# A change to a kernel

A Trainium2 kernel in raw Bass. Each change is traced through the code before it is run; then its result is given, and at the end why.

## The inputs

From the reference program:

~~~python
D_MODEL = 1024
BATCH = 1
SEQ = 1024
DEPTH = 1
CHUNK = 64
HEAD_DIM = 64
RWKV_WIDTH = D_MODEL // 2
ATT_WIDTH = D_MODEL - RWKV_WIDTH
MIX_WIDTH = RWKV_WIDTH + ATT_WIDTH
RWKV_HEADS = RWKV_WIDTH // HEAD_DIM
ATT_HEADS = ATT_WIDTH // HEAD_DIM
KV_HEADS = 2
GROUP = ATT_HEADS // KV_HEADS
KV_WIDTH = KV_HEADS * HEAD_DIM
WINDOW = 128
WINDOW_CHUNKS = WINDOW // CHUNK
DECAY_LORA = 32
ICLR_LORA = 32
VALUE_LORA = 32
GATE_LORA = 96
D_FF = 2816
CONV_WIDTH = 3
N_ATT_COLS = ATT_WIDTH + 2 * KV_WIDTH
N_RWKV_COLS0 = 3 * RWKV_WIDTH + DECAY_LORA + ICLR_LORA + GATE_LORA
N_RWKV_COLS = N_RWKV_COLS0 + VALUE_LORA
N_IN0 = N_ATT_COLS + N_RWKV_COLS0
N_IN = N_ATT_COLS + N_RWKV_COLS
RMS_EPS = 1e-6
LNX_EPS = 64e-5
NEG_INF = -1e30
kernel_name = "hybrid_rwkv7_swa_sink_convffn_adaln"
~~~

The reference program's inputs, by name, type and shape:

~~~text
x: float32 [1, 1024, 1024]
c: float32 [1, 1024]
ada_w: float32 [1, 1024, 6144]
ada_b: float32 [1, 6144]
norm_mix_g: float32 [1, 1024]
norm_ffn_g: float32 [1, 1024]
w_in0: float32 [1024, 2464]
w_in: float32 [0, 1024, 2496]
shift_mu0: float32 [1696]
shift_mu: float32 [0, 1728]
rwkv_w0: float32 [1, 512]
rwkv_w_up: float32 [1, 32, 512]
rwkv_a0: float32 [1, 512]
rwkv_a_up: float32 [1, 32, 512]
rwkv_v0: float32 [0, 512]
rwkv_v_up: float32 [0, 32, 512]
rwkv_g_up: float32 [1, 96, 512]
rwkv_k_k: float32 [1, 512]
rwkv_k_a: float32 [1, 512]
rwkv_r_k: float32 [1, 8, 64]
rwkv_lnx_g: float32 [1, 512]
rwkv_lnx_b: float32 [1, 512]
attn_q_gain: float32 [1, 64]
attn_k_gain: float32 [1, 64]
attn_sinks: float32 [1, 8]
w_out: float32 [1, 1024, 1024]
ffn_w_up: float32 [1, 1024, 5632]
ffn_conv_w: float32 [1, 3, 5632]
ffn_conv_b: float32 [1, 5632]
ffn_w_down: float32 [1, 2816, 1024]
~~~

## The kernel

This version passes the check below. Parts that the changes do not touch are left out, as marked.

~~~python
import math
from contextlib import ExitStack
import numpy as np
import concourse.bass as bass
from concourse import mybir
F32 = mybir.dt.float32
F32R = mybir.dt.float32r
ALU = mybir.AluOpType
ACT = mybir.ActivationFunctionType
AX_X = mybir.AxisListType.X
P = 128
D = 1024
S = 1024
KT = D // P
HALF = 512
CH = 64
HD = 64
RW = 512
NJ = RW // P
FF = 2816
NF = FF // P
NIN = 20
NADA = 48
NATT = 6
# ... lines 25 to 28 left out
DL, IL, GL = 32, 32, 96
NCP = HALF // P
NLEV = 5
NQ = 2 * NCP
# ... lines 33 to 45 left out
def constants():
# ... lines 47 to 56 left out
    reset = np.tile((np.arange(HALF) % CH != 0)[None, :], (P, 1))
    return np.concatenate([m.astype(np.float32) for m in mats] + [reset.astype(np.float32)], axis=1)
def build(nc, xT, condc, condb, adaw0, adaw, vecs, consts, win, loraw, jvecs, wout, wup, wdown, outT):
    with ExitStack() as ctx:
        sems = {}
        def sem(name):
            if name not in sems:
                sems[name] = ctx.enter_context(nc.semaphore(name))
            return sems[name]
        def wait(eng, name, n):
            eng.wait_ge(sem(name), n + AHEAD.get(name.rstrip("0123456789"), 0))
        def at(name, kb, shape, dt=F32):
            return nc.alloc_sbuf_tensor_at(name, shape, dt, offset=int(kb * 1024))
        projD = nc.dram_tensor("projD", (NIN - NATT, P, S), F32, kind="Internal").ap()
        mixD = nc.dram_tensor("mixD", (KT, P, S), F32, kind="Internal").ap()
        x1D = nc.dram_tensor("x1D", (KT, P, S), F32, kind="Internal").ap()
# ... lines 73 to 75 left out
        jv = at("jv", A0 + 2.5, [P, NJ * J_N])
# ... lines 77 to 87 left out
        HI = at("HI", B, [P, KT, S], F32R)
        LO = at("LO", B + 32, [P, KT, S], F32R)
        X = at("X", B + 64, [P, KT, S])
# ... lines 91 to 93 left out
        sqt = at("sqt", B + 120, [P, 2, S])
        rstd = at("rstd", B + 128, [P, S])
        sqa = at("sqa", B + 132, [P, S])
        adas = at("adas", B + 160, [P, 2, 1024])
        pr = at("pr", B + 136, [P, 2, S])
        mst = at("mst", B + 96, [P, 2, S])
        xin = at("xin", B + 104, [P, 2, S])
        actb = at("actb", B + 64, [P, NF, S])
        gu = at("gu", B + 152, [P, 2, S])
        actH = [at(f"actH{k}", A0 + 13 + 4 * k, [P, S], F32R) for k in range(NF)]
        actL = [at(f"actL{k}", B + 64 + 4 * k, [P, S], F32R) for k in range(NF)]
# ... lines 105 to 108 left out
        x1in = at("x1in", A0 + 8.5, [P, S])
        o = [B]
        def alloc(name, shape):
            words = 1
            for n in shape[1:]:
                words *= n
            t = at(name, o[0], shape)
            o[0] += words * 4 / 1024.0
# ... lines 117 to 124 stand in the diff
        pb = alloc("pb", [P, 8 * 65])
        ar = alloc("ar", [P, NCP, 2, P])
        bk = alloc("bk", [P, NCP, 2, P])
        nat = [alloc(f"nat{i}", [P, NCP, 4, P]) for i in range(2)]
        am = [alloc(f"am{i}", [P, NQ, 4, P]) for i in range(2)]
        ark = [alloc(f"ark{i}", [P, 2, NCP, P]) for i in range(2)]
        wd_ = [alloc(f"wd{i}", [P, NCP, 3, P]) for i in range(2)]
        rtz = [alloc(f"rtz{i}", [P, NCP, P])  for i in range(2)]
        g1 = [alloc(f"g1{i}", [P, HALF]) for i in range(2)]
        g2 = [alloc(f"g2{i}", [P, HALF]) for i in range(2)]
        pend = [alloc(f"pend{i}", [P, 8]) for i in range(2)]
        Xi = alloc("Xi", [P, NQ, P])
        XiT = alloc("XiT", [P, NQ, P])
        T1 = alloc("T1", [P, NQ, P])
        sh = alloc("sh", [P, 9, P])
        us = alloc("us", [P, NCP, P])
        assert o[0] <= A0 + 206, o[0]
        o[0] = B + 64
        aqkv = alloc("aqkv", [P, NATT, CH + S])
        asq = alloc("asq", [P, 2, HALF])
        assert o[0] <= B + 96
        o[0] = B + 144
        asd = alloc("asd", [P, 2, HALF])
        stg = alloc("stg", [P, 2, 512])
        sb_s = alloc("sb_s", [P, 2, 4, P])
        pe_ = alloc("pe_", [P, 2, 4, P])
        pt = alloc("pt", [P, 2, 4, P])
        vn = alloc("vn", [P, 2, P])
        sm = alloc("sm", [P, 2, 5, 4])
        negc = alloc("negc", [P, P])
        assert o[0] <= B + 168.5
        ps = ctx.enter_context(nc.psum_tensor("ps", [P, 8, HALF], F32))
# ... lines 157 to 164 left out
        def _(sp):
# ... lines 166 to 193 left out
            def in_proj(i, ada=False, store=False, last=False):
                for p in range(2):
# ... lines 196 to 202 left out
                    if store:
                        wait(sp, "evac", i * 2 + 1 + p)
                        sp.dma_start(projD[i * 2 + p - NATT], pr[:, p, :]).then_inc(sem(f"proj_out{p}"), 16)
            with sp.Fori(0, 3) as i:
                in_proj(i, ada=True)
            in_proj(3, ada=True, store=True)
            with sp.Fori(4, 9) as i:
                in_proj(i, store=True)
# ... lines 211 to 243 stand in the diff
                    wait(sp, "mix_lo_odd" if p else "mix_lo", i)
                    sp.dma_start(mst[:, p, :], mixD[i * 2 + p]).then_inc(sem(f"mix_in{p}"), 16)
            def out_proj(i, last):
# ... lines 247 to 249 left out
                for p in range(2):
# ... lines 251 to 255 left out
                    sp.dma_start(x1D[i * 2 + p], X[:, bass.ds(i * 2 + p, 1), :].rearrange("p a s -> p (a s)") ).then_inc(sem("x1_store"), 16)
            with sp.Fori(0, KT // 2 - 1) as i:
# ... lines 258 to 265 left out
            with sp.Fori(0, NF - 1) as f:
# ... lines 267 to 270 left out
            with sp.Fori(0, KT - 1) as d:
# ... lines 272 to 282 left out
        def _(act):
# ... lines 284 to 341 left out
            def attn_tile(i, p):
                t = i * 2 + p
                wait(act, "tile_mm", t + 1)
                act.activation(aqkv[:, t, CH:], two(2 * p), ACT.Copy).then_inc(sem("evac"), 1)
                split_hi(p, i * 16 + 32, t + 1)
                for hf in range(2):
                    wait(act, "qn_mm", t * 2 + hf - 1)
                    wait(act, "evac", t + 1)
                    act.activation(asq[:, hf, :], aqkv[:, t, CH + hf * HALF:CH + (hf + 1) * HALF], ACT.Square).then_inc(sem("qsq"), 1)
            def rwkv_tile(i, p):
                wait(act, "tile_mm", i * 2 + p + 1)
                wait(act, f"proj_out{p}", (i - 3) * 16)
                act.activation(pr[:, p, :], two(2 * p), ACT.Copy, scale=omu[:, bass.ds(i * 2 + p, 1)]).then_inc(sem("unmixed"), 1)
# ... lines 355 to 368 left out
            with act.Fori(4, NIN // 2) as i:
# ... lines 370 to 376 left out
            for c in (12, 14):
                exps(c, 0)
# ... lines 379 to 385 stand in the diff
            h = half
            def sigmoids(it, j):
                wait(act, "lora_mm", it * 3 + 1)
                act.activation(h["sg"], ps[:, 7, :], ACT.Sigmoid, bias=jv[:, bass.ds(j * J_N + J_W0, 1)]).then_inc(sem("lora_ev"), 1)
# ... lines 390 to 399 stand in the diff
                act.activation(pb[:, :].rearrange("p (c t) -> p c t", t=65)[:, :, 1:65],
                               h["cs"].rearrange("p (c t) -> p c t", t=CH), ACT.Exp, scale=-DEC).then_inc(sem("pexp"), 1)
# ... lines 402 to 410 left out
                wait(act, "u_mm", it * 8 + c + 1)
                act.activation(us[r, cp, :], ps[r, 4, 0:P], ACT.Copy).then_inc(sem("u"), 1)
# ... lines 413 to 431 stand in the diff
                    if not first:
                        u_evac(it - 1, 1 - par, 2 * lev)
                        u_evac(it - 1, 1 - par, 2 * lev + 1)
                    if not last:
                        if lev == 0:
                            gate_and_squares(it + 1)
                        if lev == 1:
                            decays(it + 1)
                            kk_norm(it + 1)
                if not first:
                    for cp in range(NCP):
                        y_evac(it - 1, cp)
                for cp in range(NCP):
# ... lines 445 to 467 stand in the diff
                    wait(act, f"mix_in{p}", i * 16 + 16)
                    act.activation(HI[:, i * 2 + p, :], mst[:, p, :], ACT.Copy).then_inc(sem("mix_hi"), 1)
# ... lines 470 to 483 left out
            def up(f, more):
                for p in range(2):
# ... lines 486 to 488 left out
                    act.activation(gu[:, p, :], two(2 * p + 4 * up.par), ACT.Identity,
                                   bias=vec[:, bass.ds(c + 3, 1)], scale=vec[:, bass.ds(c + 2, 1)]).then_inc(sem("conv0"), 1)
# ... lines 491 to 497 left out
            with act.Fori(0, NF // 2 - 1) as i:
# ... lines 499 to 510 left out
            with act.Fori(1, KT) as d:
# ... lines 512 to 514 left out
        def _(dve):
            def lo_row(n, t):
                wait(dve, "h_hi", n * KT + t + 1)
                dve.scalar_tensor_tensor(out=LO[:, t, :], in0=X[:, t, :], scalar=mod[:, 24 * n + t:24 * n + t + 1],
                                         in1=HI[:, t, :].bitcast(F32), op0=ALU.add, op1=ALU.subtract).then_inc(sem("h_lo"), 1)
# ... lines 520 to 524 left out
            def add_squares(t, p):
                wait(dve, "sq", t + 1)
                wait(dve, "sq_sum", t)
                dve.tensor_tensor(sqa[:, :], sqa[:, :], sqt[:, p, :], ALU.add).then_inc(sem("sq_sum"), 1)
            dve.memset(sqa[:, :], 0.0).then_inc(sem("sq_zero"), 1)
            wait(dve, "vec_in", 16)
            dve.tensor_scalar(omu[:, :], vec[:, V_MU:V_MU + NIN], -1.0, 1.0, ALU.mult, ALU.add).then_inc(sem("omu"), 1)
            dve.tensor_scalar(sbias[:, :], vec[:, V_ADAB + KT:V_ADAB + 2 * KT], 1.0, None, ALU.add).then_inc(sem("sbias"), 1)
# ... lines 533 to 535 left out
            def ada(n, s, nth):
                wait(dve, f"ada_in{s}", nth)
                wait(dve, "ada_used", n)
                dve.scalar_tensor_tensor(out=junk[:, :], in0=adat[:, s, :], scalar=1.0, in1=cond[:, :], op0=ALU.mult,
                                         op1=ALU.mult, accum_out=mod[:, bass.ds(n + KT, 1)]).then_inc(sem("ada_used"), 1)
            wait(dve, "sbias", 1)
            wait(dve, "cond", 1)
            for t in range(KT):
                ada(t, t % 4, t // 4 * 16 + 16)
                wait(dve, "ada_used", t + 1)
                dve.scalar_tensor_tensor(out=modA[:, t:t + 1], in0=mod[:, KT + t:KT + t + 1], scalar=sbias[:, t:t + 1],
                                         in1=vec[:, V_GMIX + t:V_GMIX + t + 1], op0=ALU.add, op1=ALU.mult).then_inc(sem("modA"), 1)
                wait(dve, "ada_mm", t + 1)
                dve.tensor_tensor(mod[:, t:t + 1], ps[:, 6 + t % 2, 0:1], vec[:, V_ADAB + t:V_ADAB + t + 1], ALU.add).then_inc(sem("shift"), 1)
# ... lines 550 to 562 left out
            def mix(i, p):
                wait(dve, "unmixed", i * 2 + p + 1 - NATT)
                dve.scalar_tensor_tensor(out=pr[:, p, 1:S], in0=two(2 * p)[:, 0:S - 1],
                                         scalar=vec[:, bass.ds(V_MU + i * 2 + p, 1)], in1=pr[:, p, 1:S],
                                         op0=ALU.mult, op1=ALU.add).then_inc(sem("evac"), 1)
# ... lines 568 to 571 left out
            def softmax_in(c, e):
                wait(dve, "s_ev", c + 1)
                if isinstance(c, int) and c == 0:
                    dve.memset(sb_s[:, e, :, 0:CH], NEG).then_inc(sem("s_first"), 1)
# ... lines 576 to 593 left out
            def probs(c, e):
                wait(dve, "p_exp", c * 4 + 4)
                wait(dve, "sink_exp", c + 1)
                dve.tensor_tensor(sm[:, e, 3, :], sm[:, e, 3, :], sm[:, e, 4, :], ALU.add).then_inc(sem("den"), 1)
# ... lines 598 to 601 left out
            def o_evac(c):
                wait(dve, "o_mm", c + 1)
                dve.tensor_copy(aqkv[:, 0:4, bass.ds(c * CH + CH, CH)], ps[:, 7, 256:512].rearrange("p (a b) -> p a b", b=CH)).then_inc(sem("o_ev"), 1)
# ... lines 605 to 608 left out
            dve.memset(aqkv[:, 4, 0:CH], 0.0).then_inc(sem("pads"), 1)
            dve.memset(aqkv[:, 5, 0:CH], 0.0).then_inc(sem("pads"), 1)
            head_norm(0)
            with dve.Fori(1, 3) as i:
# ... lines 613 to 628 left out
            with dve.Fori(5, NIN // 2) as i:
# ... lines 630 to 635 left out
                o_evac(c + 1)
            wait(dve, "ada_used", NADA - KT)
            dve.tensor_tensor(mod[:, 16:48], mod[:, 16:48], vec[:, V_ADAB + 16:V_ADAB + 48], ALU.add).then_inc(sem("mod"), 1)
# ... lines 639 to 649 stand in the diff
                return m.unsqueeze(1).to_broadcast([P, n, P])
# ... lines 651 to 660 stand in the diff
                wait(dve, "lora_ev", it * 3 + 1)
                dve.tensor_tensor_scan(h["cs"], cm(C_RST, 4), h["sg"], 0.0, ALU.mult, ALU.add).then_inc(sem("cs"), 1)
            def k_scaled(it, j, hf):
# ... lines 664 to 666 left out
                dve.tensor_scalar(omka[:, :], jcol(j, J_KA), -1.0, 1.0, ALU.mult, ALU.add).then_inc(sem("km_parts"), 1)
                wait(dve, "km_parts", it * 3 + 1)
                dve.tensor_scalar(h["km"], h["aa"], jcol(j, J_KA), omka[:, 0:1], ALU.mult, ALU.add).then_inc(sem("km_parts"), 1)
# ... lines 670 to 682 left out
            def keep(it, j, par):
                wait(dve, "lora_ev", it * 3 + 3)
                wait(dve, "bon", it + 1)
                dve.tensor_scalar(g1[par][:, :], h["gg"], jcol(j, J_G), None, ALU.mult).then_inc(sem("kept"), 1)
                dve.scalar_tensor_tensor(out=g2[par][:, :], in0=h["bon"], scalar=jcol(j, J_B), in1=h["gg"], op0=ALU.add, op1=ALU.mult).then_inc(sem("kept"), 1)
                dve.tensor_copy(pend[par][:, :], pb[:, :].rearrange("p (c t) -> p c t", t=65)[:, :, 64]).then_inc(sem("kept"), 1)
            def state(it, par, c):
                wait(dve, "s_mm", it * 8 + c + 1)
                for hh in range(2):
                    d = slice(64 * hh, 64 * hh + 64)
                    dve.scalar_tensor_tensor(out=sh[d, c + 1, d], in0=sh[d, c, d], scalar=pend[par][d, c:c + 1],
                                             in1=ps[d, 5, d], op0=ALU.mult, op1=ALU.add).then_inc(sem("s"), 1)
                wait(dve, "s", it * 16 + 2 * c + 2)
            def first_state(it, par):
                wait(dve, "kept", it * 3 + 3)
                wait(dve, "y_mm", it * NCP)
                if par == 0:
                    dve.memset(sh[:, 0, :], 0.0).then_inc(sem("s0"), 1)
                else:
                    dve.tensor_copy(sh[:, 0, :], sh[:, 8, :]).then_inc(sem("s0"), 1)
                wait(dve, "s0", it + 1)
            def output(it):
                wait(dve, "sd", it + 1)
                wait(dve, "y_out", it * 16)
                dve.tensor_tensor(h["yo"], h["yc"], h["ysq"], ALU.mult).then_inc(sem("y_parts"), 1)
                wait(dve, "y_parts", it * 2 + 1)
            def output2(it, par):
                dve.tensor_tensor(h["yo"], h["yo"], g1[par][:, :], ALU.mult).then_inc(sem("y_parts"), 1)
                wait(dve, "y_parts", it * 2 + 2)
                dve.tensor_tensor(h["yo"], h["yo"], g2[par][:, :], ALU.add).then_inc(sem("y_ready"), 1)
            def y_centre(it):
                wait(dve, "ymean_mm", it + 1)
                dve.scalar_tensor_tensor(out=h["yc"], in0=ps[:, 6, :], scalar=-1.0 / HD, in1=h["y"], op0=ALU.mult, op1=ALU.add).then_inc(sem("yc"), 1)
            def t1_evac(it, lev, gq):
                wait(dve, "t1_mm", it * 2 * NLEV + 2 * lev + gq + 1)
                dve.tensor_tensor(T1[:, 4 * gq:4 * gq + 4, :], ps[:, gq, :].rearrange("p (a b) -> p a b", b=P),
                                  bc(cm(C_LEV + lev), 4), ALU.mult).then_inc(sem("t1"), 1)
            def dx_evac(it, lev, gq):
# ... lines 721 to 729 stand in the diff
                    wait(dve, "am_mm", it * NQ + q + 1)
                    dve.tensor_tensor(am[par][:, q, :, :].rearrange("p a b -> p (a b)"), ps[:, q % 4, :], cm(C_M4, 4), ALU.mult).then_inc(sem("am"), 1)
                    if q % 4 == 3:
                        g4 = slice(q - 3, q + 1)
# ... lines 734 to 740 stand in the diff
                    dve.tensor_tensor(ark[par][:, hh, 2 * cpp:2 * cpp + 2, :], ps[:, a, 0:256].rearrange("p (a b) -> p a b", b=P),
                                      bc(cm(C_M4 + 1), 2), ALU.mult).then_inc(sem("ark"), 1)
                if not last:
                    kk_raw(it + 1, jn, 1 - par)
                if not first:
                    first_state(it - 1, 1 - par)
                for lev in range(NLEV):
                    z = not first and lev < 4
                    t1_evac(it, lev, 0)
                    if z:
                        state(it - 1, 1 - par, 2 * lev)
                    t1_evac(it, lev, 1)
                    dx_evac(it, lev, 0)
# ... lines 754 to 759 stand in the diff
                        if lev == 1:
                            k_scaled(it + 1, jn, 1 - par)
                        if lev == 2:
                            kk_unit(it + 1)
                        if lev == 4:
# ... lines 765 to 785 stand in the diff
            y_centre(2 * NJ - 1)
            output(2 * NJ - 1)
            output2(2 * NJ - 1, 1)
            with dve.Fori(0, KT // 2) as i:
# ... lines 790 to 793 left out
            def residual(i, p):
                wait(dve, "tile_mm", T_OUT + i * 2 + p + 1)
                wait(dve, f"xin_in{p}", i * 16 + 16)
                dve.scalar_tensor_tensor(out=X[:, i * 2 + p, :], in0=two(2 * p), scalar=mod[:, bass.ds(16 + i * 2 + p, 1)],
                                         in1=xin[:, p, :], op0=ALU.mult, op1=ALU.add).then_inc(sem("x1_made"), 1)
            with dve.Fori(0, KT // 2) as i:
# ... lines 800 to 803 left out
            dve.scalar_tensor_tensor(out=modA[:, KT:2 * KT], in0=mod[:, 32:40], scalar=1.0,
                                     in1=vec[:, V_GFFN:V_GFFN + KT], op0=ALU.add, op1=ALU.mult).then_inc(sem("modA"), 1)
# ... lines 806 to 810 left out
            def up(f, par):
                for p in range(2):
# ... lines 813 to 815 left out
                    dve.scalar_tensor_tensor(out=gu[:, p, 1:S], in0=u[:, 0:S - 1], scalar=vec[:, bass.ds(c + 1, 1)],
                                             in1=gu[:, p, 1:S], op0=ALU.mult, op1=ALU.add).then_inc(sem("conv1"), 1)
                    wait(dve, "conv1", f * 2 + p + 1)
                    dve.scalar_tensor_tensor(out=gu[:, p, 2:S], in0=u[:, 0:S - 2], scalar=vec[:, bass.ds(c, 1)],
                                             in1=gu[:, p, 2:S], op0=ALU.mult, op1=ALU.add).then_inc(sem("convolved"), 1)
# ... lines 821 to 832 left out
            with dve.Fori(0, NF // 2 - 1) as i:
# ... lines 834 to 841 left out
            def y2(d, p):
                wait(dve, "down_mm", d * 2 + 2)
                wait(dve, "x1_in", d * 16 + 16)
                dve.scalar_tensor_tensor(out=x1in[:, :], in0=two(2 * p), scalar=mod[:, bass.ds(40 + d, 1)],
                                         in1=x1in[:, :], op0=ALU.mult, op1=ALU.add).then_inc(sem("y2_made"), 1)
# ... lines 847 to 851 left out
            with dve.Fori(0, KT // 2 - 1) as i:
# ... lines 853 to 856 left out
        def _(pool):
# ... lines 858 to 861 left out
            def stage(c):
                for e in range(2):
                    wait(pool, "qn", 10)
                    pool.tensor_copy(stg[:, e, 0:256].rearrange("p (a b) -> p a b", b=CH), aqkv[:, 0:4, bass.ds(CH + (c + e) * CH, CH)]).then_inc(sem("staged"), 1)
                    pool.tensor_copy(stg[:, e, 256:384], aqkv[:, 4, bass.ds((c + e) * CH, P)]).then_inc(sem("staged"), 1)
                    pool.tensor_copy(stg[:, e, 384:512], aqkv[:, 5, bass.ds((c + e) * CH, P)]).then_inc(sem("staged"), 1)
# ... lines 868 to 875 stand in the diff
            wait(pool, "evac", NATT)
            wait(pool, "pads", 2)
            stage(0)
            split_lo(1, 10)
            with pool.Fori(5, NIN // 2 + 1) as i:
                split_lo(0, i * 2 + 1)
                wait(pool, "v_mm", i - 4)
                stage(i * 2 - 8)
                split_lo(1, i * 2 + 2)
            wait(pool, "v_mm", 7)
            stage(14)
            wait(pool, "o_out", 64)
            wait(pool, "con_in", 16)
            h = half
            def q4(t):
                return t.rearrange("p (c e t) -> p c e t", e=2, t=CH)
            def cpv(t):
                return t.rearrange("p (c t) -> p c t", t=P)
            pbv = pb[:, :].rearrange("p (c e t) -> p c e t", e=2, t=65)
# ... lines 895 to 901 stand in the diff
                pool.tensor_tensor(arv[:, :, 1], q4(r), pbv[:, :, :, 1:CH + 1], ALU.mult).then_inc(sem("scaled"), 1)
                pool.tensor_tensor(bk[:, :, 1, :], cpv(h["km"]), cpv(h["pinv"]), ALU.mult).then_inc(sem("scaled"), 1)
                wait(pool, "nkk", it + 1)
                pool.tensor_tensor(arv[:, :, 0], q4(h["kk"]), pbv[:, :, :, 0:CH], ALU.mult).then_inc(sem("scaled"), 1)
# ... lines 906 to 908 left out
                pend_b = pbv[:, :, :, CH:CH + 1].to_broadcast([P, NCP, 2, CH])
                pool.tensor_tensor(q4(h["kh"]), bkv[:, :, 1], pend_b, ALU.mult).then_inc(sem("ended"), 1)
                pool.tensor_tensor(q4(h["bh"]), bkv[:, :, 0], pend_b, ALU.mult).then_inc(sem("ended"), 1)
            def step(j, par, last=False):
                it = j * 2 + par
                jn = j if par == 0 else j + 1
                wait(pool, "scaled", it * 4 + 4)
                wait(pool, "y_mm", (it - 1) * NCP)
                pool.tensor_tensor(rtz[par][:, :, :], ar[:, :, 1, :], onesb, ALU.mult).then_inc(sem("rtz"), 1)
                for g in range(2):
                    g4 = slice(4 * g, 4 * g + 4)
                    wait(pool, "x0a", it * 4 + 2 * g + 2)
                    pool.tensor_tensor(Xi[:, g4, :], Xi[:, g4, :], ident.unsqueeze(1).to_broadcast([P, 4, P]), ALU.add).then_inc(sem("x0"), 1)
                    pool.tensor_tensor(XiT[:, g4, :], XiT[:, g4, :], ident.unsqueeze(1).to_broadcast([P, 4, P]), ALU.add).then_inc(sem("x0"), 1)
                if not last:
                    scaled(it + 1, jn, 1 - par)
            onesb = ones.unsqueeze(1).to_broadcast([P, NCP, P])
            scaled(0, 0, 0)
            step(0, 0)
            step(0, 1)
            with pool.Fori(1, NJ - 1) as j:
                step(j, 0)
                step(j, 1)
            step(NJ - 1, 0)
            step(NJ - 1, 1, last=True)
            with pool.Fori(0, KT // 2) as i:
                wait(pool, "mix_hi", i * 2 + 1)
                pool.tensor_tensor(LO[:, i * 2, :], mst[:, 0, :], HI[:, i * 2, :].bitcast(F32), ALU.subtract).then_inc(sem("mix_lo"), 1)
            with pool.Fori(0, KT // 2) as i:
                for p in range(2):
                    split_lo(p, T_OUT + 2 + i * 2 + p + 1)
            lo_rows(1)
            with pool.Fori(0, NF - 1) as i:
                for p in range(2):
                    split_lo(p, T_UP + 2 + i * 2 + p + 1)
# ... lines 944 to 947 left out
        def _(pe):
            def ssq(n):
                wait(pe, "sq_sum", n * KT + KT)
                for hf in range(2):
                    last = pe.matmul(ps[:, 4 + hf, :], ones, sqa[:, hf * HALF:(hf + 1) * HALF], start=True, stop=True)
                last.then_inc(sem("ssq_mm"), 1)
            def tile_k(p, b, k):
                wh, wl = whi[:, p, k * P:(k + 1) * P], wlo[:, p, k * P:(k + 1) * P]
                for n, (w, rows) in enumerate(((wh, HI), (wh, LO), (wl, HI))):
                    for hf in range(2):
                        last = pe.matmul(ps[:, b + hf, :], w, rows[:, k, hf * HALF:(hf + 1) * HALF],
# ... lines 959 to 978 left out
            def s_and_v(rnd, c):
# ... lines 980 to 982 left out
                wait(pe, "o_ev", c)
                for g in range(2):
                    r = slice(64 * g, 64 * g + 64)
                    for e in range(2):
                        for pp in range(2):
                            last = pe.matmul(ps[:, 4 + g, (2 * e + pp) * P:(2 * e + pp + 1) * P], stg[r, e, pp * P:(pp + 1) * P], stg[r, e, 256:384],
                                             start=(e == 0 and pp == 0), stop=True, skip_group_check=True)
# ... lines 990 to 999 left out
            def pv(rnd, c, e):
                wait(pe, "pt", c + 1)
                wait(pe, "vn", rnd + 1)
                wait(pe, "o_ev", c)
                for g in range(2):
                    last = pe.matmul(ps[64 * g:64 * g + 64, 7, 256:512], vn[:, e, 64 * g:64 * g + 64],
                                     pt[:, e, 2 * g:2 * g + 2, :].rearrange("p a b -> p (a b)"), start=True, stop=True, skip_group_check=True)
# ... lines 1007 to 1010 left out
            with pe.Fori(0, KT // 2) as i:
                for s in range(2):
                    wait(pe, f"adas_in{s}", i * 16 + 16)
                    wait(pe, "shift", i * 2 + s - 1)
                    for k in range(KT):
                        last = pe.matmul(ps[:, 6 + s, 0:1], adas[:, s, k * P:(k + 1) * P], ccol[:, k:k + 1],
                                         start=(k == 0), stop=(k == KT - 1), skip_group_check=True)
# ... lines 1018 to 1022 left out
            with pe.Fori(1, 3) as i:
# ... lines 1024 to 1029 left out
            with pe.Fori(4, NIN // 2) as i:
# ... lines 1031 to 1046 left out
            wait(pe, "lora_act", 2)
            wait(pe, "evac", NIN)
            wait(pe, "o_ev", 16)
# ... lines 1050 to 1056 stand in the diff
            def u_mm(it, par, c):
                cp, e = c // 2, c % 2
                r = slice(64 * e, 64 * e + 64)
                if e == 0:
                    for hh in range(2):
                        pe.matmul(ps[:, 4, 64 * hh:64 * hh + 64], wd_[par][:, cp, 1 + hh, :], nat[par][:, cp, 0, 64 * hh:64 * hh + 64], start=(hh == 0), stop=True, skip_group_check=True)
                if c:
                    wait(pe, "s", it * 16 + 2 * c)
                pe.matmul(ps[r, 4, 0:P], wd_[par][:, cp, 0, r], sh[:, c, :], start=False, stop=True, skip_group_check=True).then_inc(sem("u_mm"), 1)
            def s_mm(it, par, c):
                cp, e = c // 2, c % 2
                r = slice(64 * e, 64 * e + 64)
                pe.matmul(ps[:, 5, 0:P], nat[par][r, cp, 1, :], nat[par][r, cp, 0, :], start=True, stop=False, skip_group_check=True)
                wait(pe, "u", it * 8 + c + 1)
                pe.matmul(ps[:, 5, 0:P], nat[par][r, cp, 2, :], us[r, cp, :], start=False, stop=True, skip_group_check=True).then_inc(sem("s_mm"), 1)
# ... lines 1072 to 1079 stand in the diff
                    q, d = 2 * cp + hh, slice(64 * hh, 64 * hh + 64)
                    pe.matmul(ps[d, 6, 0:P], us[:, cp, d], am[par][:, q, 1, :], start=False, stop=False, skip_group_check=True)
                    last = pe.matmul(ps[d, 6, 0:P], nat[par][:, cp, 0, d], ark[par][:, hh, cp, :], start=False, stop=True, skip_group_check=True)
                last.then_inc(sem("y_mm"), 1)
            def y_mean(it):
                wait(pe, "y", it * NCP + NCP)
                sum_heads(6, h["y"], "ymean_mm")
            def y_var(it):
                wait(pe, "ysq", it + 1)
                sum_heads(6, h["ysq"], "yvar_mm")
            def t1_mm(it, par, lev, gq):
                if lev:
                    wait(pe, "xi", (it * (NLEV - 1) + lev - 1) * 2 + gq + 1)
                else:
                    wait(pe, "x0", it * 4 + 2 * gq + 2)
                for n in range(4):
                    q = 4 * gq + n
                    last = pe.matmul(ps[:, gq, n * P:(n + 1) * P], am[par][:, q, 0, :], Xi[:, q, :], start=(n == 0), stop=True, skip_group_check=True)
# ... lines 1098 to 1121 stand in the diff
                for q in range(NQ):
                    cp, hh = q // 2, q % 2
                    r = slice(64 * hh, 64 * hh + 64)
                    if q >= 4:
                        wait(pe, "am", it * NQ + q - 3)
                    else:
# ... lines 1128 to 1135 stand in the diff
                    hh, cpp = a // 2, a % 2
                    r = slice(64 * hh, 64 * hh + 64)
                    wait(pe, "am", it * NQ + 4 + a + 1)
                    for n in range(2):
                        cp = 2 * cpp + n
                        mm = pe.matmul(ps[:, a, n * P:(n + 1) * P], bk[r, cp, 1, :], ar[r, cp, 1, :], start=(n == 0), stop=True, skip_group_check=True)
# ... lines 1142 to 1145 left out
                if not first:
                    wait(pe, "s0", it)
                wait(pe, "ark", it * 4 + 4)
                for lev in range(NLEV):
                    z = not first and lev < 4
# ... lines 1151 to 1153 left out
                    elif not first:
# ... lines 1155 to 1158 left out
                    elif not first:
# ... lines 1160 to 1163 left out
                    elif not first:
# ... lines 1165 to 1168 left out
                    elif not first:
# ... lines 1170 to 1182 left out
                for cp in range(NCP):
                    wait(pe, "xit", it * 2 * NLEV + 2 * NLEV)
                    for hh in range(2):
                        q = 2 * cp + hh
                        pe.matmul(ps[64 * hh:64 * hh + 64, cp, 0:P], nat[par][:, cp, 3, 64 * hh:64 * hh + 64], XiT[:, q, :], start=True, stop=True, skip_group_check=True)
                    for hh in range(2):
                        q = 2 * cp + hh
                        mm = pe.matmul(ps[:, cp, (1 + hh) * P:(2 + hh) * P], am[par][:, q, 3, :], XiT[:, q, :], start=False, stop=True, skip_group_check=True)
# ... lines 1191 to 1199 stand in the diff
                lora(0, 0, n)
            wait(pe, "lora_ev", 3)
            wait(pe, "ksq", 1)
            sum_heads(7, h["ksq"], "kss_mm")
            wait(pe, "nrm", 1)
# ... lines 1205 to 1211 stand in the diff
            step(NJ - 1, 0)
            step(NJ - 1, 1, last=True)
# ... lines 1214 to 1219 stand in the diff
            for cp in range(NCP):
                y_mm(end, 1, cp)
            y_mean(end)
            y_var(end)
            wait(pe, "y_ready", 2 * NJ)
# ... lines 1225 to 1230 left out
            with pe.Fori(1, KT // 2) as i:
# ... lines 1232 to 1243 left out
            with pe.Fori(1, NF // 2) as i:
                up_tiles(i, 0)
                up_tiles(i, 1)
            def down_tile(d, p, first=False):
                wait(pe, "y2_made", d - 1)
                for k in range(NF):
# ... lines 1250 to 1252 left out
                    if first:
                        wait(pe, "act_lo_odd" if k % 2 else "act_lo", k // 2 + 1)
                    wh, wl = dhi[hf][:, kk * P:(kk + 1) * P], dlo[hf][:, kk * P:(kk + 1) * P]
                    for n, (w, rows) in enumerate(((wh, actH), (wh, actL), (wl, actH))):
                        for nh in range(2):
                            last = pe.matmul(ps[:, 2 * p + nh, :], w, rows[k][:, nh * HALF:(nh + 1) * HALF],
# ... lines 1259 to 1262 left out
            down_tile(0, 0, first=True)
            down_tile(1, 1)
            with pe.Fori(1, KT // 2) as i:
                down_tile(i * 2, 0)
                down_tile(i * 2 + 1, 1)
def kernel(**inputs):
# ... lines 1269 to 1271 left out
    A = {k: np.asarray(v) for k, v in inputs.items()}
# ... lines 1273 to 1307 left out
    loraw = np.zeros((NJ, P, 2, P), np.float32)
# ... lines 1309 to 1313 left out
    jn = [A["rwkv_w0"][0], A["rwkv_a0"][0], A["rwkv_k_k"][0], A["rwkv_k_a"][0], A["rwkv_r_k"][0].reshape(-1),
# ... lines 1315 to 1339 left out
~~~

## The check

Each version is built for the chip and then run in the instruction-level simulator with its race detector on. The run must end, and the outputs must be finite and agree with the reference within bounds. A version can fail by a data race, a semaphore race, a deadlock, NaN or inf, wrong values, a read of memory that it has not written, or a refusal by the build. The simulator fills memory that was never written with NaN and refuses most reads of bytes that still belong to an earlier tile.

## Change 1, to the kernel above

~~~diff
--- before.py
+++ after.py
@@ -117,8 +117,8 @@
             return t
         lwa = alloc("lwa", [P, S])
         lg = alloc("lg", [P, S])
-        lw = alloc("lw", [P, 2, P])
-        rkv = alloc("rkv", [P, 3, S])
+        lw = [alloc(f"lw{i}", [P, 2, P]) for i in range(2)]
+        rkv = [alloc(f"rkv{i}", [P, 3, HALF]) for i in range(2)]
         half = {n: alloc(n, [P, HALF])[:, :] for n in (
             "sg", "aa", "gg", "cs", "pinv", "kk", "ksq", "nrm", "km", "t2", "kh", "bh", "t3", "bon",
             "y", "yc", "ysq", "yo")}
@@ -211,33 +211,33 @@
             in_proj(9, store=True, last=True)
             for p in range(2):
                 wait(sp, f"proj_out{p}", 16 * (NIN - NATT) // 2)
-            wait(sp, "o_ev", 16)
-            for t in range(4):
-                sp.dma_start(mixD[4 + t], aqkv[:, t, CH:]).then_inc(sem("o_out"), 16)
             wait(sp, "tile_mm", NIN)
             sp.dma_start(lwa[:, :], projD[0]).then_inc(sem("lora_in"), 16)
             sp.dma_start(lg[:, :], projD[1]).then_inc(sem("lora_in"), 16)
             sp.dma_start(jv[:, :], jvecs).then_inc(sem("jv_in"), 16)
-            def load_pair(j):
-                sp.dma_start(rkv[:, :, :], projD[bass.ds(j * 3 + 2, 3)].rearrange("a p s -> p a s")).then_inc(sem("rkv_in"), 16)
-                sp.dma_start(lw[:, :, :], loraw[j]).then_inc(sem("rkv_in"), 16)
+            def load_half(j, hf):
+                sp.dma_start(rkv[hf][:, :, :], projD[bass.ds(j * 3 + 2, 3), :, hf * HALF:(hf + 1) * HALF].rearrange("a p s -> p a s")).then_inc(sem(f"rkv_in{hf}"), 16)
+                sp.dma_start(lw[hf][:, :, :], loraw[j]).then_inc(sem(f"rkv_in{hf}"), 16)
             def store_y(j, hf):
                 wait(sp, "y_ready", j * 2 + hf + 1)
                 sp.dma_start(mixD[j, :, hf * HALF:(hf + 1) * HALF], half["yo"]).then_inc(sem("y_out"), 16)
-            def rwkv(j, last=False):
-                if not last:
-                    it = j * 2 + 1
-                    wait(sp, "x0", it * 4 + 1)
-                    load_pair(j + 1)
-                store_y(j, 0)
-            load_pair(0)
-            rwkv(0)
+            def next_half(j, hf):
+                wait(sp, "am", (j * 2 + hf) * NQ + 1)
+                load_half(j + 1, hf)
+            load_half(0, 0)
+            load_half(0, 1)
+            wait(sp, "o_ev", 16)
+            for t in range(4):
+                sp.dma_start(mixD[4 + t], aqkv[:, t, CH:]).then_inc(sem("o_out"), 16)
+            for hf in range(2):
+                next_half(0, hf)
             with sp.Fori(1, NJ - 1) as j:
-                store_y(j - 1, 1)
-                rwkv(j)
-            store_y(NJ - 2, 1)
-            rwkv(NJ - 1, True)
-            store_y(NJ - 1, 1)
+                for hf in range(2):
+                    next_half(j, hf)
+                    store_y(j - 1, hf)
+            for j in (NJ - 2, NJ - 1):
+                for hf in range(2):
+                    store_y(j, hf)
             wait(sp, "y_out", 16 * 2 * NJ)
             with sp.Fori(0, KT // 2) as i:
                 for p in range(2):
@@ -379,7 +379,6 @@
                 exps(c + 1, 1)
                 pt_evac(c, 0)
                 pt_evac(c + 1, 1)
-            wait(act, "o_out", 64)
             wait(act, "lora_in", 32)
             act.activation(lwa[0:DL, :], lwa[0:DL, :], ACT.Tanh).then_inc(sem("lora_act"), 1)
             act.activation(lg[0:GL, :], lg[0:GL, :], ACT.Sigmoid).then_inc(sem("lora_act"), 1)
@@ -390,10 +389,12 @@
                 wait(act, "lora_mm", it * 3 + 2)
                 act.activation(h["aa"], ps[:, 7, :], ACT.Sigmoid, bias=jv[:, bass.ds(j * J_N + J_A0, 1)]).then_inc(sem("lora_ev"), 1)
                 act.preload_act_table_set("natural_log_exp_and_others")
-            def gate_and_squares(it):
+            def gate_and_squares(it, first=False):
                 wait(act, "kkr", it + 1)
                 act.activation(h["ksq"], h["kk"], ACT.Square).then_inc(sem("ksq"), 1)
                 wait(act, "lora_mm", it * 3 + 3)
+                if not first:
+                    wait(act, "kept", it * 3)
                 act.activation(h["gg"], ps[:, 7, :], ACT.Copy).then_inc(sem("lora_ev"), 1)
             def decays(it):
                 wait(act, "cs", it + 1)
@@ -413,19 +414,22 @@
             def y_evac(it, cp):
                 wait(act, "y_mm", it * NCP + cp + 1)
                 act.activation(h["y"][:, cp * P:(cp + 1) * P], ps[:, 6, 0:P], ACT.Copy).then_inc(sem("y"), 1)
-            def y_var(it):
+            def y_square(it):
                 wait(act, "yc", it + 1)
                 act.activation(h["ysq"], h["yc"], ACT.Square).then_inc(sem("ysq"), 1)
+            def y_var(it):
                 wait(act, "yvar_mm", it + 1)
                 act.activation(h["ysq"], ps[:, 6, :], ACT.Ln, bias=vec[:, V_LEPS:V_LEPS + 1], scale=1.0 / HD).then_inc(sem("yln"), 1)
                 wait(act, "yln", it + 1)
                 act.activation(h["ysq"], h["ysq"], ACT.Exp, scale=-0.5).then_inc(sem("sd"), 1)
-            def step(j, par, first=False, last=False):
+            def step(j, par, first=False, second=False, last=False):
                 it = j * 2 + par
                 jn = j if par == 0 else j + 1
                 for cp in range(NCP):
                     wait(act, "nat_mm", it * NCP + cp + 1)
                     act.activation(nat[par][:, cp, :, :].rearrange("p a b -> p (a b)"), ps[:, cp, :], ACT.Copy).then_inc(sem("nat"), 1)
+                if not first and not second:
+                    y_var(it - 2)
                 if not last:
                     sigmoids(it + 1, jn)
                 for lev in range(4):
@@ -445,23 +449,25 @@
                     wait(act, "wd_mm", it * NCP + cp + 1)
                     act.activation(wd_[par][:, cp, :, :].rearrange("p a b -> p (a b)"), ps[:, cp, 0:384], ACT.Copy).then_inc(sem("wd"), 1)
                 if not first:
-                    y_var(it - 1)
+                    y_square(it - 1)
             wait(act, "jv_in", 16)
             sigmoids(0, 0)
-            gate_and_squares(0)
+            gate_and_squares(0, first=True)
             decays(0)
             kk_norm(0)
             step(0, 0, first=True)
-            step(0, 1)
+            step(0, 1, second=True)
             with act.Fori(1, NJ - 1) as j:
                 step(j, 0)
                 step(j, 1)
             step(NJ - 1, 0)
             step(NJ - 1, 1, last=True)
+            y_var(2 * NJ - 2)
             for c in range(8):
                 u_evac(2 * NJ - 1, 1, c)
             for cp in range(NCP):
                 y_evac(2 * NJ - 1, cp)
+            y_square(2 * NJ - 1)
             y_var(2 * NJ - 1)
             with act.Fori(0, KT // 2) as i:
                 for p in range(2):
@@ -639,11 +645,8 @@
             wait(dve, "tile_mm", NIN)
             for p in range(2):
                 wait(dve, f"proj_out{p}", 16 * (NIN - NATT) // 2)
-            wait(dve, "o_out", 64)
-            dve.memset(sh[:, :, :], 0.0).then_inc(sem("sh_zero"), 1)
             pb3 = pb[:, :].rearrange("p (c t) -> p c t", t=65)
             dve.memset(pb3[:, :, 0:1], 1.0).then_inc(sem("pb_one"), 1)
-            wait(dve, "sh_zero", 1)
             wait(dve, "pb_one", 1)
             h = half
             def bc(m, n):
@@ -651,10 +654,10 @@
             def jcol(j, a):
                 return jv[:, bass.ds(j * J_N + a, 1)]
             def rows(j, hf):
-                return (rkv[:, a, hf * HALF:(hf + 1) * HALF] for a in range(3))
+                return (rkv[hf][:, a, :] for a in range(3))
             def kk_raw(it, j, hf):
                 r, k, v = rows(j, hf)
-                wait(dve, "rkv_in", j * 32 + 32)
+                wait(dve, f"rkv_in{hf}", j * 32 + 32)
                 wait(dve, "ended", it * 2)
                 dve.tensor_scalar(h["kk"], k, jcol(j, J_KK), -1.0, ALU.mult, ALU.mult).then_inc(sem("kkr"), 1)
             def decay_sum(it):
@@ -721,9 +724,9 @@
                 g4 = slice(4 * gq, 4 * gq + 4)
                 wait(dve, "dx_mm", it * 2 * NLEV + 2 * lev + gq + 1)
                 if lev < NLEV - 1:
-                    dve.tensor_tensor(Xi[:, g4, :], ps[:, 2, :].rearrange("p (a b) -> p a b", b=P), Xi[:, g4, :], ALU.add).then_inc(sem("xi"), 1)
-                dve.tensor_tensor(XiT[:, g4, :], ps[:, 3, :].rearrange("p (a b) -> p a b", b=P), XiT[:, g4, :], ALU.add).then_inc(sem("xit"), 1)
-            def step(j, par, first=False, last=False):
+                    dve.tensor_tensor(Xi[:, g4, :], ps[:, gq, :].rearrange("p (a b) -> p a b", b=P), Xi[:, g4, :], ALU.add).then_inc(sem("xi"), 1)
+                dve.tensor_tensor(XiT[:, g4, :], ps[:, 2 + gq, :].rearrange("p (a b) -> p a b", b=P), XiT[:, g4, :], ALU.add).then_inc(sem("xit"), 1)
+            def step(j, par, first=False, second=False, last=False):
                 it = j * 2 + par
                 jn = j if par == 0 else j + 1
                 for q in range(NQ):
@@ -734,7 +737,6 @@
                         wait(dve, "am", it * NQ + q + 1)
                         dve.tensor_tensor(Xi[:, g4, :], am[par][:, g4, 2, :], bc(cm(C_OFF1), 4), ALU.mult).then_inc(sem("x0a"), 1)
                         dve.tensor_tensor(XiT[:, g4, :], am[par][:, g4, 0, :], bc(cm(C_OFF1T), 4), ALU.mult).then_inc(sem("x0a"), 1)
-                keep(it, j, par)
                 for a in range(4):
                     hh, cpp = a // 2, a % 2
                     wait(dve, "ark_mm", it * 4 + a + 1)
@@ -754,6 +756,12 @@
                     if z:
                         state(it - 1, 1 - par, 2 * lev + 1)
                     dx_evac(it, lev, 1)
+                    if lev == 0:
+                        if not first and not second:
+                            output(it - 2)
+                            output2(it - 2, par)
+                            wait(dve, "y_ready", it - 1)
+                        keep(it, j, par)
                     if not last:
                         if lev == 0:
                             decay_sum(it + 1)
@@ -765,21 +773,24 @@
                             bonus(it + 1, jn, 1 - par)
                 if not first:
                     y_centre(it - 1)
-                    output(it - 1)
-                    output2(it - 1, 1 - par)
             wait(dve, "jv_in", 16)
             kk_raw(0, 0, 0)
             decay_sum(0)
             k_scaled(0, 0, 0)
             kk_unit(0)
             bonus(0, 0, 0)
+            wait(dve, "o_out", 64)
+            dve.memset(sh[:, :, :], 0.0).then_inc(sem("sh_zero"), 1)
+            wait(dve, "sh_zero", 1)
             step(0, 0, first=True)
-            step(0, 1)
+            step(0, 1, second=True)
             with dve.Fori(1, NJ - 1) as j:
                 step(j, 0)
                 step(j, 1)
             step(NJ - 1, 0)
             step(NJ - 1, 1, last=True)
+            output(2 * NJ - 2)
+            output2(2 * NJ - 2, 0)
             first_state(2 * NJ - 1, 1)
             for c in range(8):
                 state(2 * NJ - 1, 1, c)
@@ -868,8 +879,10 @@
             def split_lo(p, n):
                 wait(pool, "whi_made", n)
                 pool.tensor_tensor(wlo[:, p, :], wraw[:, p, :], whi[:, p, :].bitcast(F32), ALU.subtract).then_inc(sem("wlo_made"), 1)
+            split_lo(0, 1)
+            split_lo(1, 2)
             lo_rows(0)
-            with pool.Fori(0, 4) as i:
+            with pool.Fori(1, 4) as i:
                 for p in range(2):
                     split_lo(p, i * 2 + p + 1)
             split_lo(0, 9)
@@ -895,7 +908,7 @@
             arv = ar[:, :, :, :].rearrange("p c a (e t) -> p c a e t", e=2)
             bkv = bk[:, :, :, :].rearrange("p c a (e t) -> p c a e t", e=2)
             def scaled(it, j, hf):
-                r = rkv[:, 0, hf * HALF:(hf + 1) * HALF]
+                r = rkv[hf][:, 0, :]
                 wait(pool, "km_parts", it * 3 + 3)
                 wait(pool, "pexp", it * 2 + 2)
                 wait(pool, "ark_mm", it * 4)
@@ -1050,7 +1063,7 @@
             h = half
             def lora(it, hf, n):
                 tok = slice(hf * HALF, (hf + 1) * HALF)
-                w, x = ((lw[0:DL, 0, :], lwa[0:DL, tok]), (lw[DL:DL + IL, 0, :], lwa[DL:DL + IL, tok]), (lw[0:GL, 1, :], lg[0:GL, tok]))[n]
+                w, x = ((lw[hf][0:DL, 0, :], lwa[0:DL, tok]), (lw[hf][DL:DL + IL, 0, :], lwa[DL:DL + IL, tok]), (lw[hf][0:GL, 1, :], lg[0:GL, tok]))[n]
                 pe.matmul(ps[:, 7, :], w, x, start=True, stop=True).then_inc(sem("lora_mm"), 1)
             def sum_heads(bank, src, what):
                 pe.matmul(ps[:, bank, :], blk, src, start=True, stop=True).then_inc(sem(what), 1)
@@ -1072,8 +1085,11 @@
             def y_mm(it, par, cp):
                 if cp:
                     wait(pe, "y", it * NCP + cp)
+                elif isinstance(it, int) and it == 0:
+                    wait(pe, "rtz", 1)
                 else:
                     wait(pe, "rtz", it + 1)
+                    wait(pe, "yln", it)
                 for e in range(2):
                     pe.matmul(ps[:, 6, 64 * e:64 * e + 64], sh[:, 2 * cp + e, :], rtz[par][:, cp, 64 * e:64 * e + 64], start=(e == 0), stop=False, skip_group_check=True)
                 for hh in range(2):
@@ -1098,24 +1114,22 @@
                 last.then_inc(sem("t1_mm"), 1)
             def dx_mm(it, par, lev, gq):
                 wait(pe, "t1", it * 2 * NLEV + 2 * lev + gq + 1)
-                if lev or gq:
-                    wait(pe, "xit", (it * NLEV + lev) * 2 + gq)
                 for n in range(4):
                     q = 4 * gq + n
                     if lev < NLEV - 1:
-                        pe.matmul(ps[:, 2, n * P:(n + 1) * P], XiT[:, q, :], T1[:, q, :], start=(n == 0), stop=True, skip_group_check=True)
-                    last = pe.matmul(ps[:, 3, n * P:(n + 1) * P], T1[:, q, :], XiT[:, q, :], start=(n == 0), stop=True, skip_group_check=True)
+                        pe.matmul(ps[:, gq, n * P:(n + 1) * P], XiT[:, q, :], T1[:, q, :], start=(n == 0), stop=True, skip_group_check=True)
+                    last = pe.matmul(ps[:, 2 + gq, n * P:(n + 1) * P], T1[:, q, :], XiT[:, q, :], start=(n == 0), stop=True, skip_group_check=True)
                 last.then_inc(sem("dx_mm"), 1)
-            def step(j, par, first=False, last=False):
+            def step(j, par, first=False, second=False, last=False):
                 it = j * 2 + par
                 jn = j if par == 0 else j + 1
                 wait(pe, "scaled", it * 4 + 4)
                 wait(pe, "ended", it * 2 + 2)
-                if not first:
-                    wait(pe, "wd", it * NCP)
                 for cp in range(NCP):
+                    if not first:
+                        wait(pe, "wd", it * NCP - NCP + cp + 1)
                     t128 = slice(cp * P, (cp + 1) * P)
-                    srcs = (rkv[:, 2, par * HALF + cp * P:par * HALF + (cp + 1) * P], h["kh"][:, t128], h["bh"][:, t128], ar[:, cp, 0, :])
+                    srcs = (rkv[par][:, 2, t128], h["kh"][:, t128], h["bh"][:, t128], ar[:, cp, 0, :])
                     for a, src in enumerate(srcs):
                         mm = pe.transpose(ps[:, cp, a * P:(a + 1) * P], src, ident)
                     mm.then_inc(sem("nat_mm"), 1)
@@ -1128,8 +1142,10 @@
                         wait(pe, "nat", it * NCP + q + 1)
                     pe.matmul(ps[:, q % 4, 0:256], bk[r, cp, 0, :], ar[r, cp, :, :].rearrange("p a b -> p (a b)"), start=True, stop=True, skip_group_check=True)
                     pe.matmul(ps[:, q % 4, 256:512], ar[r, cp, 0, :], bk[r, cp, :, :].rearrange("p a b -> p (a b)"), start=False, stop=True, skip_group_check=True).then_inc(sem("am_mm"), 1)
+                if not first and not second:
+                    y_var(it - 2)
                 if not last:
-                    wait(pe, "rkv_in", jn * 32 + 32)
+                    wait(pe, f"rkv_in{1 - par}", jn * 32 + 32)
                     wait(pe, "bon", it + 1)
                     lora(it + 1, 1 - par, 0)
                 for a in range(4):
@@ -1191,9 +1207,7 @@
                     mm.then_inc(sem("wd_mm"), 1)
                     if cp == 1 and not first:
                         y_mean(it - 1)
-                if not first:
-                    y_var(it - 1)
-            wait(pe, "rkv_in", 32)
+            wait(pe, "rkv_in0", 32)
             for n in range(3):
                 if n:
                     wait(pe, "lora_ev", n)
@@ -1205,7 +1219,7 @@
             wait(pe, "rk_prod", 1)
             sum_heads(7, h["t3"], "bon_mm")
             step(0, 0, first=True)
-            step(0, 1)
+            step(0, 1, second=True)
             with pe.Fori(1, NJ - 1) as j:
                 step(j, 0)
                 step(j, 1)
@@ -1214,6 +1228,7 @@
             end = 2 * NJ - 1
             wait(pe, "wd", end * NCP + NCP)
             wait(pe, "s0", end + 1)
+            y_var(end - 1)
             for c in range(8):
                 u_mm(end, 1, c)
                 s_mm(end, 1, c)
~~~

### Trace

1. Hunks in order.
   - `lw` and `rkv` become two tiles each, [P,2,P] and [P,3,HALF].
   - SP: loads are per half on `rkv_in0`/`rkv_in1`, gated by `am`. The `o_out` stores move after the first loads, and y stores run later.
   - ACT: the `o_out` wait goes and a `kept` wait comes before writing `gg`. `y_var` splits into `y_square(it-1)` at step end and `y_var(it-2)` after the nat evacuation.
   - DVE: the `sh` memset and `o_out` wait move later. dx evacuation reads banks gq and 2+gq. `keep` and `output(it-2)` sit at the end of level 0.
   - Pool: two `split_lo` calls move before `lo_rows(0)`, and `r` comes from `rkv[hf]`.
   - PE: per-half operands, dx in banks gq and 2+gq without the `xit` wait, `wd` waited per cp, `y_var(it-2)` after am, and a `yln` wait before `y_mm`.

2. Space and overlap, in KiB from B. `lwa`, `lg` end at 8, `lw` at 10, `rkv` at 22 and the 18 halves at 58. `pb` ends at 60.03, `ar` 64.03, `bk` 68.03, `nat` 84.03, `am` 116.03, `ark` 124.03, `wd` 136.03, `rtz` 140.03. `g1`/`g2` end at 148.03, `pend` 148.09, `Xi`/`XiT`/`T1` 160.09, `sh` 164.59 and `us` 166.59. B itself is left out. `adas` ends at B+168, so the new end lies below the end of a range already in use. The total grows by 1 KiB. The assert against A0+206 allows B up to A0+39.4. `actH` ends at A0+101 and `actL` begins at B+64, which fits B near A0+37.

3. Does anything overwrite `aqkv` (B+64 to B+89.5) before the output DMA has read it? SP loads reach only B+22 and come after `wait(sp, "tile_mm", NIN)`, so HI is free. Before the first step ACT writes `lwa`, `lg`, halves and `pb`, all below 60.03. DVE writes halves, `pb` and small columns. `ar` crosses B+64 by 32 bytes, but Pool writes it after `wait(pool, "o_out", 64)`. ACT's `nat` needs `nat_mm`, PE needs `scaled`, and Pool again stands behind `o_out`. DVE's `sh` memset and `am` follow its own `o_out` wait. No early write remains.

4. Can `o_out` block for ever? SP needs `o_ev` 16, and DVE has executed all `o_evac` calls before this section. SP's earlier loads need only projection results.

5. Reload of `rkv[hf]` and `lw[hf]`: is one `am` increment enough? For j=0, hf=0 SP waits for `am` 1, and for hf=1 for 9. The am evacuation of q=0 follows `am_mm`, which follows all four transposes reading `rkv[par][:, 2, t128]` on PE, whose matmuls complete in order. PE had waited for `scaled` it*4+4, which covers Pool's read of r. DVE's `kk_raw`, `k_scaled` and `bonus` of this `it` precede its am instruction in a strict FIFO. The three `lora` matmuls of this `it` ran a step earlier. All readers are covered.

6. Counts on `rkv_in0`: two DMAs of 16 give 32 for j=0 and 64 for j=1. The j=1 pair is issued only after consumers passed 32, so no mixed completions meet a wait. Loop j=1,2 loads j=2,3, and none goes past 3. PE's `rkv_in{1 - par}` with `jn` matches: step 1 waits for `rkv_in0` 64, loaded after `am` 1.

7. SP order against y. Loop j=1: `am` 17 (step 2), then `y_ready` 1 made by `output(0)` in step 2 with `y_out` 0. Next `am` 25 (step 3), then `y_ready` 2, whose `output(1)` needs `y_out` 16 from the store just issued. Middle, j=2: `am` 33, `y_ready` 3, `am` 41, `y_ready` 4. The tail stores 4 to 7, and `output(6)` follows step 7. `output(7)` waits for `y_out` 112, reached by store 6. No cycle.

8. Levels. `t1_mm` writes bank gq, DVE reads it and increments `t1`; `dx_mm` waits for that count, then writes gq and 2+gq. The next `t1_mm` waits for `xi` of the same gq, so bank gq has been read. Is bank 2+gq, and `XiT`, safe without the `xit` wait? DVE issues `dx_evac(lev, gq)` before `t1_evac(lev+1, gq)`, and DVE is strict FIFO. So `t1` for lev+1, which `dx_mm` waits for, comes after the XiT add completed. At level 0 the `x0` wait in `t1_mm` covers Pool's adds, and `ark` it*4+4 frees banks 0 to 3. The wd phase still waits for every `xit`. Each dx group starts with `start=(n == 0)`, clearing the bank bits, and no older group there is still open.

9. Per-cp `wd` wait: it=1, cp=0 waits for 1 and cp=3 for 4. Bank cp is exactly the one ACT evacuated, and by am all four have passed, as `u_mm` reading `wd_` needs.

10. `keep` moved after level 0. Its `gg` read versus ACT's next write: `wait(act, "kept", it * 3)` with it+1 equals all three increments of `keep(it)`. `pb` is rewritten by `decays(it+1)` after `cs`, and `decay_sum(it+1)` stands behind `keep`. `g1[par]` and `g2[par]` are last read by `output2(it-2, par)`, followed by the `y_ready` it-1 wait. `first_state(it-1)` needs `kept` from the previous step.

11. Does that new ACT wait lock? ACT did `u_evac` 0 and 1 first, and `ksq` is incremented before the wait. DVE reaches `keep` after level-0 PE work and `sd` it-1, whose ACT `y_var(it-2)` ran earlier. PE must not wait for the third `lora_ev` before `dx_mm(0, 1)`. Its placement is in left-out lines; the printed `elif` skeleton leaves a tail after the four matmul groups, and nothing printed shows a cycle.

12. Bank 6 and the y buffers. `y_mean(it-1)` ends in `y_centre(it-1)`, then `ysq`, then PE `y_var(it-1)` in the next step, then ACT Ln gives `yln`. `y_mm(it)` waits for `yln` it, so bank 6 and `h["y"]` are free. Example: `y_mm(1)` in step 2 waits for 1, from `y_var(0)` earlier in step 2. At the end `y_mm(7)` waits for 7, from `y_var(6)` placed before the last chain on PE and ACT. `h["ysq"]` is rewritten by `y_square(it)` only after `yc` it+1, which DVE makes after `output(it-1)` read it. `h["yc"]` is likewise rewritten only after `output(it-1)` read it and DVE passed the `y_parts` wait behind that read.

13. ACT's `y_var(it-2)` before `sigmoids` waits for `yvar_mm`. PE reaches it after eight pairs of am matmuls that need only nat and DVE, and `ysq` it-1 was made at the end of ACT's previous step. There is no ring.

14. Pool's early `split_lo(0,1)` and `(1,2)`: the first two `whi` tiles must exist before any tile matmul, since `attn_tile` makes only t+2 onwards. Waits 1 and 2 match, and the loop from 1 continues with 3. Addresses of `wlo` and the body of `lo_rows` are left out, so no fault can be read there.

15. Weighing: every moved read found an ordering edge and the counts agree at first, middle and last trips. The riskiest new access is `dx_mm` reading `XiT` and overwriting bank 2+gq without `xit`. It is closed by `wait(pe, "t1", it * 2 * NLEV + 2 * lev + gq + 1)` together with DVE's FIFO order. The remaining doubt is the unseen PE lora placement against the `kept` wait. The forecast is a pass.

Verdict before the run: it passes the check (chance of passing: 83 in 100).

### Result

The version deadlocked.

~~~text
DeadlockException: Deadlock detected!
simulate(): machine quiescent with 17 timeline(s) still parked — deadlock:
  core 0 I-1481: parked on SemWait { wait: SyncWait { sync_type: semaphore, id: 205, ant_name: Some("yvar_mm"), wait_mode: sem_ge_imm, wait_value: Some(7), wait_reg: None }, receive_overhead_ns: 8 }
  core 0 I-3562: parked on SemWait { wait: SyncWait { sync_type: semaphore, id: 207, ant_name: Some("sd"), wait_mode: sem_ge_imm, wait_value: Some(7), wait_reg: None }, receive_overhead_ns: 11 }
  core 0 I-514: parked on SemWait { wait: SyncWait { sync_type: semaphore, id: 154, ant_name: Some("y_ready"), wait_mode: sem_ge_imm, wait_value: Some(7), wait_reg: None }, receive_overhead_ns: 0 }
[cut]
~~~

## Trying a fix

The printed waits match `yvar_mm` 7 in ACT's `y_var(6)`, `sd` 7 in DVE's `output(6)`, and `y_ready` 7 in SP's store of iteration 6; the other parked timelines are cut. After step 7, PE executes `wait(pe, "s0", end + 1)`, needing 8, before `y_var(end - 1)`, which makes `yvar_mm` 7. DVE makes `s0` 8 in `first_state(2 * NJ - 1, 1)`, but change 1 put `output(2 * NJ - 2)` ahead of it. That output needs `sd` 7, hence `yvar_mm` 7: a cycle. The added PE line after the `s0` wait sets it off. The repair tried here issues that sum without needing `s0` 8. Moving it above the wait keeps DVE's order. Inside `step` PE issues `y_var(it-2)` before its `s0` wait, so no twin slip stands there.

~~~diff
--- before.py
+++ after.py
@@ -1228,6 +1228,6 @@
             end = 2 * NJ - 1
             wait(pe, "wd", end * NCP + NCP)
+            y_var(end - 1)
             wait(pe, "s0", end + 1)
-            y_var(end - 1)
             for c in range(8):
                 u_mm(end, 1, c)
~~~

`y_var(6)` needs only `ysq` 7, which ACT makes at the end of step 7 after `yc` 7; that count also shows bank 6 was read. Then `yvar_mm` 7, `sd` 7, `output(6)` and `s0` 8 can follow in turn. `output(6)` finds `y_out` 96 from stores 0 to 5. No count or address moves, and `y_mm(7)` keeps its `yln` 7 wait. What remains is a later fault that the deadlock hid, in the tail or in left-out lines. Chance of passing: 90 in 100.

The patched version passed the check.

The run confirms that the tail completes with `y_var(end - 1)` above the `s0` wait, and the check found no later fault behind the ring; the patched version was not run on a chip. The patch cures the fault. It swaps two lines, adds no wait and gives up no part of the change. By the code, calling `first_state(2 * NJ - 1, 1)` before `output(2 * NJ - 2)` on DVE would also break the ring; no run tested that.

## Why change 1 failed

The deciding rule comes from the code: each engine runs its own stream in order, and these waits form a closed ring on every schedule. In the first kernel `y_var(it - 1)` and `output(it - 1)` ended each step, so both came before the tail's `s0` wait and `first_state`. A chip would hang too (not run); the Trainium skill's page "Debugging Trainium Hangs" lists unsatisfiable semaphore waits as a cause.

The trace in hindsight. Step 12 went wrong. It says `y_mm(7)` waits for 7, "from `y_var(6)` placed before the last chain on PE and ACT". That checked the call against the work after it, not against the `s0` wait printed just before it on PE.

Step 7 also fails: it lets `output(6)` follow step 7 and closes with "No cycle" without asking what `sd` 7 needs. Step 13's "There is no ring" looked only at the in-step call, where PE meets `y_var(it - 2)` after the am matmuls; the tail call has a different place.

Listing the three tails side by side shows the ring, and all of its lines were printed. Step 15's remaining doubt, the lora placement against `kept`, was not the fault. The patched version keeps that order.

To carry over. When a change defers a stage by one iteration, write out the peeled tail of each engine separately and follow every wait in front of the deferred call to its producer. A clean loop body does not settle the tail's order.
